# A change to a kernel

A Trainium2 kernel in Tile for eight cores. Each change is traced through the code before it is run; then its result is given, and at the end why.

## The inputs

From the reference program:

~~~python
D_MODEL = 1024
BATCH = 1
SEQ = 256
DEPTH = 2
N_MIXERS = 2
N_FOX = (DEPTH + 1) // 2
N_HGRN = DEPTH // 2
FOX_HEADS = 16
FOX_HEAD_DIM = D_MODEL // FOX_HEADS
FOX_BLOCK_Q = 128
HGRN_EXPAND = 128
HGRN_HEADS = D_MODEL // HGRN_EXPAND
HGRN_CHUNK = 64
D_FF = ((8 * D_MODEL // 3 + 127) // 128) * 128
N_SUB = 3
EPS = 1e-6
kernel_name = "fox_hgrn2_macaron_adaln_hybrid"
_drawn_inputs = setup_float32
def setup_float32(seed: int = 0) -> dict:
    key = jax.random.key(0)
    ks = jax.random.split(key, 16)
    D, F = D_MODEL, D_FF
    return {
        "x": _normal(ks[0], (BATCH, SEQ, D), 1.0),
        "c": _normal(ks[1], (BATCH, D), 1.0),
        "ada_w": _normal(ks[2], (DEPTH, D, N_SUB * 3 * D), D ** -0.5),
        "ada_b": _normal(ks[3], (DEPTH, N_SUB * 3 * D), 0.02),
        "norm_g": 1.0 + _normal(ks[4], (DEPTH, N_SUB, D), 0.02),
        "ffn_w_up": _normal(ks[5], (DEPTH, 2, D, 2 * F), D ** -0.5),
        "ffn_w_down": _normal(ks[6], (DEPTH, 2, F, D), F ** -0.5),
        "fox_w_in": _normal(ks[7], (N_FOX, D, 4 * D + FOX_HEADS), D ** -0.5),
        "fox_b_f": 2.0 + _normal(ks[8], (N_FOX, FOX_HEADS), 0.5),
        "fox_w_out": _normal(ks[9], (N_FOX, D, D), D ** -0.5),
        "hgrn_w_in": _normal(ks[10], (N_HGRN, D, 4 * D), D ** -0.5),
        "hgrn_norm_g": 1.0 + _normal(ks[11], (N_HGRN, D), 0.02),
        "hgrn_w_out": _normal(ks[12], (N_HGRN, D, D), D ** -0.5),
        "hgrn_lb_logits": _normal(ks[13], (DEPTH, D), 0.5),
        "final_norm_g": 1.0 + _normal(ks[14], (D,), 0.02),
    }
def setup_float32(seed=0):
    import zlib
    import numpy as np
    out = dict(_drawn_inputs(seed))
    spreads = {}
    factors = {}
    for name, (base, spread) in spreads.items():
        noise = np.random.default_rng([zlib.crc32(name.encode()), seed]).standard_normal(out[name].shape)
        drawn = base * np.exp(spread * noise) if base else spread * noise
        out[name] = __import__('jax').numpy.asarray(drawn.astype(out[name].dtype))
    for name, factor in factors.items():
        out[name] = (out[name] * factor).astype(out[name].dtype)
    return out
def setup_inputs():
    return {k: jnp.asarray(v).astype(jnp.bfloat16) for k, v in setup_float32(0).items()}
~~~

## The kernel

This version passes the check below. Parts that the changes do not touch are left out, as marked.

~~~python
import numpy as np
import ml_dtypes
from concourse import mybir, bass
from concourse.tile import TileContext
BF = mybir.dt.bfloat16
F32 = mybir.dt.float32
F32R = mybir.dt.float32r
AF = mybir.ActivationFunctionType
OP = mybir.AluOpType
AX = mybir.AxisListType
ALL8 = ("core_a", "core_b", "hbm")
EPS = 1e-6
FT = [128, 128, 96]
def input_shard_spec():
    return {
        "x": (None, None, ALL8),
        "c": (None, ALL8),
        "ada_w": (None, ALL8, None),
        "norm_g": (None, None, ALL8),
        "ffn_w_down": (None, None, ALL8, None),
        "fox_b_f": (None, ALL8),
        "fox_w_out": (None, ALL8, None),
# ... lines 23 to 27 left out
def _tables():
    bf = ml_dtypes.bfloat16
    i = np.arange(128)
    ident = np.eye(128, dtype=np.float32)
# ... lines 32 to 36 left out
    for l in range(7):
        B = 2 ** (l + 1)
# ... lines 39 to 53 left out
def kernel(tc: TileContext, ins: dict, outs: list) -> None:
# ... lines 55 to 57 left out
    ins = {k: v[tuple(slice(None) for _ in v.shape)] for k, v in ins.items()}
# ... lines 59 to 61 left out
    V, S, G, P, SP = nc.vector, nc.scalar, nc.gpsimd, nc.tensor, nc.sync
# ... lines 63 to 74 left out
    with pool_cm as sb, ps_cm as ps, man:
        def T(shape, dt, name, bufs=1, tag=None):
            return sb.tile(shape, dt, name=name, tag=tag or name, bufs=bufs)
        def PS(shape, tag, dt=F32):
            return ps.tile(shape, dt, name=tag, tag=tag, bufs={"up": 3, "y": 2, "sm": 3}[tag])
# ... lines 80 to 84 left out
        w_hq = T([128, 8, 2, 128], BF, "whq")
        w_hv = T([128, 8, 2, 128], BF, "whv")
        w_ho = T([128, 1024], BF, "who")
        tabA = T([128, 4, 128], BF, "tabA")
        tabB = T([128, 9, 128], F32R, "tabB")
        tabBb = T([128, 9, 128], BF, "tabBb")
        tabC = T([128, 8, 128], BF, "tabC")
        ident, tri, stri, cmask = (tabA[:, k, :] for k in range(4))
# ... lines 93 to 95 left out
        u_rc = [u_b[s % 2] for s in range(7)]
        a_rc = [a_b[s % 2] for s in range(6)]
        s_rc = [s_b[s % 2] for s in range(7)]
# ... lines 99 to 101 left out
        def load(dst, src, pace=0):
            i = SP.dma_start(out=dst, in_=src)
            if pace and len(last_dma) >= pace:
                tc.add_manual_dep(
                    i.ins,
                    last_dma[-pace].ins.name,
                    mybir.DependencyInfo(mybir.DependencyClass.Sync, mybir.DependencyReason.DATA),
                    reason="pace",
                )
            last_dma.append(i)
        def pslice(w):
            return bass.ds(pid * w, w)
        ada_t = {}
        def load_ada(s):
            t = T([128, 3072], BF, f"ada{s}", bufs=3, tag="ada")
            ada_t[s] = t
            l, sub = divmod(s, 3)
            for hf in range(4):
                load(
                    t[:, hf * 768 : (hf + 1) * 768],
                    ins["ada_w"][l, :, sub * 3072 + hf * 768 : sub * 3072 + (hf + 1) * 768],
                    pace=PACE[0],
                )
        def load_up(n):
            l, e = divmod(n, 2)
            src = ins["ffn_w_up"][l, e].rearrange("(k p) f -> p k f", p=128)
            for kk in range(4):
                for j in range(2):
                    load(
                        w_up[n][:, kk * 2 : kk * 2 + 2, j, :],
                        src[:, kk * 2 : kk * 2 + 2, bass.ds(pid * 352 + j * 2816, 352)],
                        pace=PACE[0],
                    )
        def load_dn(n):
            l, e = divmod(n, 2)
            for i in range(3):
                load(w_dn[n][: FT[i], i, :], ins["ffn_w_down"][l, e, i * 128 : i * 128 + FT[i], :], pace=PACE[0])
        def load_fox():
            src = ins["fox_w_in"][0].rearrange("(k p) f -> p k f", p=128)
            for dst, j in ((w_fq[:, :, 0, :], 0), (w_fq[:, :, 1, :], 1), (w_fv[:, :, 0:128], 2), (w_fq[:, :, 2, :], 3)):
                for kk in range(2):
                    r = slice(kk * 4, kk * 4 + 4)
                    load(dst[:, r, :], src[:, r, bass.ds(pid * 128 + j * 1024, 128)], pace=PACE[0])
            load(w_fv[:, :, 128:130], src[:, :, bass.ds(pid * 2 + 4096, 2)], pace=PACE[0])
            load(w_fo[:], ins["fox_w_out"][0], pace=PACE[0])
        def load_hgrn():
            src = ins["hgrn_w_in"][0].rearrange("(k p) f -> p k f", p=128)
            for dst, j in ((w_hq[:, :, 0, :], 0), (w_hv[:, :, 0, :], 1), (w_hv[:, :, 1, :], 2), (w_hq[:, :, 1, :], 3)):
                for kk in range(2):
                    r = slice(kk * 4, kk * 4 + 4)
                    load(dst[:, r, :], src[:, r, bass.ds(pid * 128 + j * 1024, 128)], pace=PACE[0])
            load(w_ho[:], ins["hgrn_w_out"][0], pace=PACE[0])
        PACE = [0]
# ... lines 155 to 160 left out
        S.dma_start(out=ccol[:], in_=ins["c"].rearrange("o p -> p o"))
        S.dma_start(out=xin[:], in_=ins["x"][0].rearrange("(h t) d -> t h d", h=2))
        S.dma_start(out=tabA[:].rearrange("p a b -> p (a b)"), in_=d_a[:, :])
        S.dma_start(out=rows[18:24, :], in_=ins["norm_g"].rearrange("l s d -> (l s) d"))
        S.dma_start(out=rows2[2:4, :], in_=ins["hgrn_lb_logits"])
        S.dma_start(out=rows2[0:1, :], in_=ins["final_norm_g"].rearrange("(o d) -> o d", o=1))
        S.dma_start(out=rows2[1:2, :], in_=ins["hgrn_norm_g"])
# ... lines 168 to 183 left out
        load_ada(4)
        load(tabC[:].rearrange("p a b -> p (a b)"), d_c[:, :], pace=PACE[0])
        load_hgrn()
        load_ada(5)
        load_up(3)
        load_dn(3)
        with tc.collective(replica_groups=[list(range(8))], shared_outs=shared, sems=48) as cc:
            sem_i = [0]
            def send(dst, src, acquire, **kw):
                sem = cc.sems[sem_i[0]]
                sem_i[0] += 1
                inc = cc.remote_dma_broadcast_einops(dst, src, remote_sem=sem, **kw)
                cc.wait_inc(sem, inc, acquire=[acquire])
            AG = "R p f -> S p R f"
            A2A = "R p S f -> S p R f"
            SSP = "R p f -> S (R p) f"
# ... lines 200 to 202 left out
            V.memset(ones128[:], 1.0 / 128)
            ones8 = T([8, 128], F32, "ones8")
            V.memset(ones8[:], 1.0 / 1024)
            onesr = T([128, 128], F32R, "onesr")
            V.memset(onesr[:].bitcast(F32), 1.0)
            mhalf = T([128, 1], F32, "mhalf")
            V.memset(mhalf[:], -0.5)
            epsc = T([128, 1], F32, "epsc")
            V.memset(epsc[:], EPS)
            xT = T([128, 2, 128], F32, "xT")
            cond = T([128, 1], BF, "cond")
            ce = T([128, 1], F32, "ce")
            S.activation(ce[:], ccol[:], AF.Exp, scale=-1.0)
            V.tensor_scalar(ce[:], ce[:], 1.0, None, OP.add)
            V.reciprocal(ce[:], ce[:])
            V.tensor_tensor(cond[:], ccol[:], ce[:], OP.mult)
            cols = T([128, 24], F32, "cols")
            cols2 = T([128, 4], F32, "cols2")
            px = PS([128, 2, 128], "up", BF)
            for h in range(2):
                P.transpose(px[:, h, :], xin[:, h, :], ident)
            V.tensor_copy(xT[:], px[:])
            gp = [T([128, 1], F32, f"gp{s}") for s in range(6)]
            gate = [T([128, 1], F32, f"gate{s}") for s in range(6)]
            shf = [T([128, 1], F32, f"shf{s}") for s in range(6)]
            def mods_mm(s):
                pm = PS([128, 24], "sm")
                for j in range(3):
                    for b in range(8):
                        k = j * 8 + b
                        P.matmul(
                            pm[:, k : k + 1], ada_t[s][:, k * 128 : (k + 1) * 128], cond[:], start=True, stop=True
                        )
                ms = T([128, 8, 3], F32, "msend", bufs=2)
                S.activation(ms[:].rearrange("p b j -> p j b"), pm[:].rearrange("p (j b) -> p j b", j=3), AF.Copy)
                send(m_rc[s][:], ms[:], m_rc[s][:], rearrange=A2A)
            def mods_fin(s):
                mod = T([128, 3], F32, "mod", bufs=2)
                V.tensor_reduce(mod[:], m_rc[s][:].rearrange("p r j -> p j r"), AX.X, OP.add)
                V.tensor_tensor(mod[:], mod[:], cols[:, s * 3 : s * 3 + 3], OP.add)
                V.tensor_scalar(gp[s][:], mod[:, 1:2], 1.0, cols[:, 18 + s : 19 + s], OP.add, OP.mult)
                V.tensor_scalar(gate[s][:], mod[:, 2:3], 1.0 if s in (1, 4) else 0.5, None, OP.mult)
                V.tensor_copy(shf[s][:], mod[:, 0:1])
            idf = T([128, 128], F32, "idf")
            G.tensor_copy(idf[:], ident)
            lb = T([128, 1], F32, "lb")
            oml = T([128, 1], F32, "oml")
            lnoml = T([128, 1], F32, "lnoml")
            lbrow = T([128, 128], F32, "lbrow")
            def lb_setup():
                pr = PS([128, 4], "sm", BF)
                P.transpose(pr[:], rows2[:], tabA[0:4, 0, 0:4])
                V.tensor_copy(cols2[:], pr[:])
                lbt = T([128, 4], F32, "lbt")
                V.tensor_tensor(lbt[:, 0:1], cols2[:, 2:3], cols2[:, 3:4], OP.max)
                V.tensor_scalar(lbt[:, 1:3], cols2[:, 2:4], lbt[:, 0:1], None, OP.subtract)
                S.activation(lbt[:, 1:3], lbt[:, 1:3], AF.Exp)
                V.tensor_tensor(lbt[:, 3:4], lbt[:, 1:2], lbt[:, 2:3], OP.add)
                V.reciprocal(lbt[:, 3:4], lbt[:, 3:4])
                V.tensor_tensor(lb[:], lbt[:, 2:3], lbt[:, 3:4], OP.mult)
                V.tensor_tensor(oml[:], lbt[:, 1:2], lbt[:, 3:4], OP.mult)
                S.activation(lnoml[:], oml[:], AF.Ln)
                lbB = T([128, 128], F32, "lbB")
                V.tensor_copy(lbB[:], lb[:].to_broadcast([128, 128]))
                return lbB
            def lb_setup2(lbB):
                plb = PS([128, 128], "sm")
                P.matmul(plb[:], lbB[:], idf[:], start=True, stop=True)
                V.tensor_copy(lbrow[:], plb[:])
            def norm_send(s, h):
                u = T([128, 129], BF, "u", bufs=4)
                if s < 6:
                    V.tensor_scalar(u[:, 0:128], xT[:, h, :], gp[s][:], None, OP.mult)
                    n = 128
                    if h == 0:
                        V.tensor_copy(u[:, 128:129], shf[s][:])
                        n = 129
                    send(u_rc[s][h][:, :, 0:n], u[:, 0:n], u_rc[s][h][:], repeat=AG)
                else:
                    V.tensor_scalar(u[:, 0:128], xT[:, h, :], cols2[:, 0:1], None, OP.mult)
                    pt = PS([128, 128], "sm", BF)
                    P.transpose(pt[:], u[:, 0:128], ident)
                    ut = T([128, 128], BF, "ut", bufs=2)
                    V.tensor_copy(ut[:], pt[:])
                    send(u_rc[s][h][:, :, 0:128], ut[:], u_rc[s][h][:], repeat=AG)
            def norm_sq(s, h):
                sq = T([128, 128], BF, "sq", bufs=4)
                S.activation(sq[:], xT[:, h, :], AF.Square)
                sqs[s, h] = sq
            sqs = {}
            def ss_send(s, h):
                sq = sqs[s, h]
                pq = PS([1, 128], "sm")
                P.matmul(pq[:], onesb[:, 0:1], sq[:], start=True, stop=True)
                ss = T([1, 128], F32, "ss", bufs=4)
                S.activation(ss[:], pq[:], AF.Copy)
                send(s_rc[s][h][:], ss[:], s_rc[s][h][:], repeat=SSP)
            def reduce_x(s, h):
                py = PS([128, 128], "sm")
                for r in range(8):
                    P.matmul(py[:], ident, a_rc[s][h][:, r, :], start=r == 0, stop=r == 7)
                V.scalar_tensor_tensor(xT[:, h, :], py[:], gate[s][:], xT[:, h, :], OP.mult, OP.add)
            def Ra(s, h):
                if s > 0:
                    reduce_x(s - 1, h)
                norm_send(s, h)
                norm_sq(s, h)
            def R(s, h):
                Ra(s, h)
                ss_send(s, h)
            def rstd_c(s, h):
                pm = PS([128, 1], "sm")
                P.matmul(pm[:], s_rc[s][h][:], ones8[:, 0:1], start=True, stop=True)
                r0 = T([128, 1], F32, "rstd0", bufs=2)
                V.tensor_scalar(r0[:], pm[:], EPS, None, OP.add)
                r = T([128, 1], F32, "rstdc", bufs=2)
                G.tensor_tensor(r[:], r0[:], mhalf[:], OP.pow)
                dg = T([128, 128], F32R, "rdiag", bufs=2)
                S.activation(dg[:], idf[:], AF.Copy, scale=r[:, 0:1])
                return r, dg
            def rstd_b(dg):
                pm = PS([128, 128], "sm")
                P.matmul(pm[:], onesr[:], dg[:], start=True, stop=True)
                r = T([128, 128], F32, "rstd", bufs=2)
                S.activation(r[:], pm[:], AF.Copy)
                return r
            bias_u = {}
            def U(s, h, n, hook, pre, post):
                hid = T([128, 3, 128], BF, "hid", bufs=2)
                N = 129 if h == 0 else 128
                urc = u_rc[s][h]
                pus = []
                def mm(i, j):
                    nf = FT[i]
                    if j == 0:
                        pus.append(PS([128, 2, 129], "up"))
                    for k in range(8):
                        P.matmul(
                            pus[i][:nf, j, 0:N],
                            w_up[n][:, k, j, i * 128 : i * 128 + nf],
                            urc[:, k, 0:N],
                            start=k == 0,
                            stop=k == 7,
                        )
# ... lines 347 to 361 left out
                def act2(i):
                    nf = FT[i]
                    t, sl = ts[i]
                    V.scalar_tensor_tensor(
                        hid[:nf, i, :], t[:nf, 1, :], bias_u[i][:nf, 1:2], sl[:nf], OP.add, OP.mult
                    )
# ... lines 368 to 409 left out
                return hid
            def D(s, h, parts, scale=None):
                ys = T([128, 8, 128], BF, "ys", bufs=2)
                py = [PS([128, 4, 128], "y") for _ in range(2)]
                for i, (w, a) in enumerate(parts):
                    for q in range(2):
                        for j in range(4):
                            c0 = (q * 4 + j) * 128
                            P.matmul(
                                py[q][:, j, :],
                                w[:, c0 : c0 + 128],
                                a,
                                start=i == 0 and j == 0,
                                stop=i == len(parts) - 1,
                                skip_group_check=True,
                            )
                if scale is not None:
                    sc = scale[:].unsqueeze(1).to_broadcast([128, 4, 128])
                    V.tensor_tensor(ys[:, 0:4, :], py[0][:], sc, OP.mult)
                    V.tensor_tensor(ys[:, 4:8, :], py[1][:], sc, OP.mult)
                else:
                    S.activation(ys[:, 0:4, :], py[0][:], AF.Copy)
                    V.tensor_copy(ys[:, 4:8, :], py[1][:])
                send(a_rc[s][h][:], ys[:], a_rc[s][h][:], rearrange=A2A)
            def ffn(s, h, n, hook, pre=None, post=None):
                hid = U(s, h, n, hook, pre, post)
                D(s, h, [(w_dn[n][: FT[i], i, :], hid[: FT[i], i, :]) for i in range(3)])
            def bias_tok(urc, w, width, extra=None):
                pb = PS([1, width], "sm")
                for k in range(8):
                    P.matmul(pb[:], urc[:, k, 128:129], w(k), start=k == 0, stop=k == 7 and extra is None)
                if extra is not None:
                    P.matmul(pb[:], onesb[0:1, 0:1], extra, start=False, stop=True)
                row = T([1, width], F32R, f"brow{width}")
                S.activation(row[:], pb[:], AF.Copy)
                return row
            def bias_tok2(row, width):
                pb = PS([128, width], "sm")
                P.matmul(pb[:], onesr[0:1, :], row[:], start=True, stop=True)
                bt = T([128, width], F32, f"btok{width}")
                S.activation(bt[:], pb[:], AF.Copy)
                return bt
            def feat(pf, i, urc, h, w):
                N = 129 if h == 0 else 128
                for k in range(8):
                    P.matmul(pf[:, i, 0:N], w(k), urc[:, k, 0:N], start=k == 0, stop=k == 7)
            def sigm(o, z):
                S.activation(o, z, AF.Exp, scale=-1.0)
                S.activation(o, o, AF.Ln, bias=1.0)
                S.activation(o, o, AF.Exp, scale=-1.0)
            fx = {}
            def fox1(s, h, hook):
                urc = u_rc[s][h]
                if h == 0:
# ... lines 464 to 504 left out
                if h == 0:
                    S.activation(b3[:, 2:3], pf[:, 2, 128:129], AF.Copy)
                vt = T([128, 128], BF, f"fv{h}")
                V.scalar_tensor_tensor(vt[:], pt[:, 0:128], rc[:], bt[:, 0:128], OP.mult, OP.add)
                fx["v", h] = vt
                V.tensor_tensor(t3[:, 2], pf[:, 2, 0:128], rb[:], OP.mult)
                fx["k", h] = 128 * (h + 1)
                sg = T([128, 128], F32, "fsg", bufs=2)
                fx["a", h] = t3, qT, sg
            def fox2(s, h):
                K = fx["k", h]
                t3, qT, sg = fx["a", h]
                b3, kT = fx["b3"], fx["kT"]
                sc = [PS([128, 256], "up") for _ in range(2)]
                for hd in range(2):
                    r0 = hd * 64
                    P.matmul(
                        sc[hd][:, 0:K], qT[r0 : r0 + 64, :], kT[r0 : r0 + 64, 0:K], start=True, stop=False,
                        skip_group_check=True,
                    )
                mx = T([128, 2], F32, "fmx", bufs=2)
                for hd in range(2):
                    P.matmul(sc[hd][:, K - 128 : K], ident, cmask, start=False, stop=False, skip_group_check=True)
                    for b in range(h + 1):
                        for m in range(2):
                            P.matmul(
                                sc[hd][:, b * 128 : b * 128 + 128],
                                fx["z", b][:, m, hd : hd + 1].to_broadcast([128, 128]),
                                tri if b == h else stri,
                                start=False,
                                stop=m == 1,
                                skip_group_check=True,
                            )
                    V.tensor_reduce(mx[:, hd : hd + 1], sc[hd][:, 0:K], AX.X, OP.max)
                V.tensor_scalar(mx[:], mx[:], -0.125, None, OP.mult)
                pr = T([128, 2, 256], BF, "fp", bufs=2)
                rs = T([128, 2], F32, "frs", bufs=2)
                for hd in range(2):
                    S.activation(
                        pr[:, hd, 0:K], sc[hd][:, 0:K], AF.Exp, bias=mx[:, hd : hd + 1], scale=0.125,
                        accum_out=rs[:, hd : hd + 1],
                    )
                fx["e", h] = pr, rs
            def fox2b(s, h):
                K = fx["k", h]
                pr, rs = fx["e", h]
                t3, qT, sg = fx["a", h]
                b3 = fx["b3"]
                V.reciprocal(rs[:], rs[:])
                pn = T([128, 2, 256], BF, "fpn", bufs=2)
                for hd in range(2):
                    V.tensor_scalar(pn[:, hd, 0:K], pr[:, hd, 0:K], rs[:, hd : hd + 1], None, OP.mult)
                zg = T([128, 128], F32, "fzg", bufs=2)
                V.tensor_scalar(zg[:], t3[:, 2, :], b3[:, 2:3], -40.0, OP.add, OP.max)
                sigm(sg[:], zg[:])
                fx["p", h] = pn, sg
            def fox3a(s, h):
                K = fx["k", h]
                pn, sg = fx["p", h]
                pT = T([128, 2, 2, 128], BF, "fpT", bufs=2)
                for hd in range(2):
                    pp = PS([128, 2, 128], "sm", BF)
                    for b in range(h + 1):
                        P.transpose(pp[:, b, :], pn[:, hd, b * 128 : b * 128 + 128], ident)
                    (S.copy if hd else V.tensor_copy)(pT[:, hd, 0 : h + 1, :], pp[:, 0 : h + 1, :])
                fx["pT", h] = pT
            def fox3b(s, h):
                pT = fx["pT", h]
                pn, sg = fx["p", h]
                po = PS([128, 128], "up")
                for hd in range(2):
                    r0 = hd * 64
                    for b in range(h + 1):
                        P.matmul(
                            po[r0 : r0 + 64, :], fx["v", b][:, r0 : r0 + 64], pT[:, hd, b, :], start=b == 0, stop=b == h,
                            skip_group_check=True,
                        )
                og = T([128, 128], BF, "fog", bufs=2)
                V.tensor_tensor(og[:], po[:], sg[:], OP.mult)
                fx["og", h] = og
            def fox3c(s, h):
                D(s, h, [(w_fo[:], fx["og", h][:])])
            hg = {}
            def hg1p(s, h, hook):
                urc = u_rc[s][h]
                wv = lambda k: w_hv[:, k].rearrange("p a b -> p (a b)")
                if h == 0:
                    S.preload_act_table_set("natural_log_exp_and_others")
                rc, dg = rstd_c(s, h)
                if h == 0:
                    row = bias_tok(urc, wv, 256)
                pz = PS([128, 256], "up")
                for k in range(8):
                    P.matmul(pz[:], urc[:, k, 0:128], wv(k), start=k == 0, stop=k == 7)
                pf = PS([128, 3, 129], "up")
                if h == 0:
                    hg["bt"] = bias_tok2(row, 256)
                feat(pf, 0, urc, h, lambda k: w_hq[:, k, 0, :])
                if hook:
                    hook[0]()
                rb = rstd_b(dg)
                feat(pf, 1, urc, h, lambda k: w_hv[:, k, 0, :])
                if hook:
                    hook[1]()
                feat(pf, 2, urc, h, lambda k: w_hq[:, k, 1, :])
                hg["p", h] = pz, pf, rc, rb
            def hg1e(s, h):
                pz, pf, rc, rb = hg["p", h]
                zt = T([128, 256], F32, "hzt", bufs=2)
                V.scalar_tensor_tensor(zt[:], pz[:], rc[:], hg["bt"][:], OP.mult, OP.add)
                e = T([128, 256], F32, "he", bufs=2)
                V.tensor_scalar(e[:], zt[:], -40.0, None, OP.max)
                S.activation(e[:], e[:], AF.Exp, scale=-1.0)
                f = T([128, 128], F32, "hf", bufs=2)
                V.tensor_tensor(f[:], e[:, 0:128], lbrow[:], OP.mult)
                S.activation(e[:], e[:], AF.Ln, bias=1.0)
                S.activation(f[:], f[:], AF.Ln, bias=1.0)
                L = T([128, 128], F32R, "hL", bufs=2)
                V.tensor_tensor(L[:], f[:], e[:, 0:128], OP.subtract)
                S.activation(e[:, 128:256], e[:, 128:256], AF.Exp, scale=-1.0)
                vt = T([128, 128], BF, f"hv{h}")
                V.tensor_tensor(vt[:], zt[:, 128:256], e[:, 128:256], OP.mult)
                hg["v", h] = vt
                if h == 0:
                    b3 = T([128, 3], F32, "hb3")
                    S.activation(b3[:], pf[:, :, 128], AF.Copy)
                    hg["b3"] = b3
                b3 = hg["b3"]
                t3 = T([128, 3, 128], F32, "t3", bufs=2)
                V.tensor_tensor(t3[:], pf[:, :, 0:128], rb[:].unsqueeze(1).to_broadcast([128, 3, 128]), OP.mult)
                qT = T([128, 128], BF, "hqT", bufs=2)
                kT = T([128, 128], BF, "hkT", bufs=2)
                ek = T([128, 128], F32, "hek", bufs=2)
                V.tensor_scalar(ek[:], t3[:, 1, :], b3[:, 1:2], 40.0, OP.add, OP.min)
                S.activation(ek[:], ek[:], AF.Exp)
                S.activation(ek[:], ek[:], AF.Ln, bias=1.0)
                S.activation(kT[:], ek[:], AF.Exp, bias=lnoml[:, 0:1], scale=-1.0)
                S.activation(qT[:], t3[:, 0, :], AF.Identity, bias=b3[:, 0:1])
                zg = T([128, 128], F32, "hzg", bufs=2)
                eg = T([128, 128], F32, "heg", bufs=2)
                V.tensor_scalar(zg[:], t3[:, 2, :], b3[:, 2:3], None, OP.add)
                V.tensor_scalar(eg[:], zg[:], -40.0, None, OP.max)
                hg["a", h] = L, kT, qT, zg, eg
            def hg2(s, h):
                L, kT, qT, zg, eg = hg["a", h]
                E = T([128, 8, 128], BF, "hE", bufs=2)
                for q in range(2):
                    pe = PS([128, 4, 128], "y")
                    if q == 0 or h == 0:
                        P.matmul(
                            pe[:].rearrange("p a b -> p (a b)"),
                            L[:],
                            tabB[:, q * 4 : q * 4 + 4, :].rearrange("p a b -> p (a b)"),
                            start=True,
                            stop=True,
                        )
                    else:
                        P.matmul(
                            pe[:, 0:3].rearrange("p a b -> p (a b)"),
                            L[:],
                            tabB[:, 4:7, :].rearrange("p a b -> p (a b)"),
                            start=True,
                            stop=True,
                        )
                        P.matmul(pe[:, 3], L[:], tabB[:, 8, :], start=True, stop=True)
                    S.activation(E[:, q * 4 : q * 4 + 4, :], pe[:], AF.Exp)
                EK = T([128, 8, 128], BF, "hEK", bufs=2)
                EQ = T([128, 8, 128], BF, "hEQ", bufs=2)
                kb = kT[:].unsqueeze(1)
                qb = qT[:].unsqueeze(1)
                nk, nq = (4, 3) if h == 0 else (3, 4)
                V.tensor_tensor(EK[:, 0:4], E[:, 0:4], kb.to_broadcast([128, 4, 128]), OP.mult)
                V.tensor_tensor(EQ[:, 0:4], E[:, 0:4], qb.to_broadcast([128, 4, 128]), OP.mult)
                V.tensor_tensor(EK[:, 4 : 4 + nk], E[:, 4 : 4 + nk], kb.to_broadcast([128, nk, 128]), OP.mult)
                V.tensor_tensor(EQ[:, 4 : 4 + nq], E[:, 4 : 4 + nq], qb.to_broadcast([128, nq, 128]), OP.mult)
                hg["e", h] = EK, EQ
            def hg3(s, h):
                L, kT, qT, zg, eg = hg["a", h]
                EK, EQ = hg["e", h]
                Am = T([128, 8, 128], BF, "hAm", bufs=2)
                for q in range(2):
                    pa = PS([128, 4, 128], "up")
                    for i in range(4):
                        l = q * 4 + i
                        lk, rq = (EK[:, l, :], EQ[:, l, :]) if l < 7 else (kT[:], qT[:])
                        P.matmul(pa[:, i, :], lk, rq, start=True, stop=True)
                    V.tensor_tensor(Am[:, q * 4 : q * 4 + 4], pa[:], tabC[:, q * 4 : q * 4 + 4, :], OP.mult)
                if h == 0:
                    hg["KC"] = EK
                else:
                    pc = PS([128, 128], "sm")
                    P.matmul(pc[:], hg["KC"][:, 7, :], EQ[:, 7, :], start=True, stop=True)
                    Ac = T([128, 128], BF, "hAc")
                    S.activation(Ac[:], pc[:], AF.Copy)
                    hg["Ac"] = Ac
                hg["m", h] = Am
                sigm(eg[:], eg[:])
                V.scalar_tensor_tensor(eg[:], zg[:], cols2[:, 1:2], eg[:], OP.mult, OP.mult)
            def hg4(s, h, hook):
                eg = hg["a", h][4]
                Am = hg["m", h]
                vt = hg["v", h]
                po = PS([128, 128], "sm")
                for l in range(8):
                    P.matmul(po[:], vt[:], Am[:, l, :], start=l == 0, stop=l == 7 and h == 0)
                if h == 1:
                    P.matmul(po[:], hg["v", 0][:], hg["Ac"][:], start=False, stop=True)
                og = T([128, 128], BF, "hog", bufs=2)
                V.tensor_tensor(og[:], po[:], eg[:], OP.mult)
                osq = T([128, 128], BF, "hosq", bufs=2)
                S.activation(osq[:], po[:], AF.Square)
                if hook:
                    hook[0]()
                pn = PS([128, 128], "sm")
                P.matmul(pn[:], ones128[:], osq[:], start=True, stop=True)
                rs = T([128, 128], F32, "hrs", bufs=2)
                S.activation(rs[:], pn[:], AF.Ln, bias=epsc[:, 0:1])
                S.activation(rs[:], rs[:], AF.Exp, scale=-0.5)
                D(s, h, [(w_ho[:], og[:])], rs)
                if hook:
                    hook[1]()
            def final(h):
                rc, _ = rstd_c(6, h)
                o = T([128, 8, 128], BF, "ofin", bufs=2)
                V.tensor_scalar(o[:], u_rc[6][h][:, :, 0:128], rc[:], None, OP.mult)
                SP.dma_start(out=out[0, h * 128 : h * 128 + 128, :], in_=o[:].rearrange("p a b -> p (a b)"))
            norm_sq(0, 0)
            norm_sq(0, 1)
            ss_send(0, 0)
            ss_send(0, 1)
            mods_mm(0)
            lb_setup2(lb_setup())
            S.preload_act_table_set("silu_and_others")
            pr = PS([128, 24], "sm", BF)
            P.transpose(pr[:], rows[:], tabA[0:24, 0, 0:24])
            V.tensor_copy(cols[:], pr[:])
            mods_fin(0)
            norm_send(0, 0)
            norm_send(0, 1)
            def hooks(s, h):
                return (lambda: Ra(s, h), lambda: ss_send(s, h))
            def run_ffn(s, n):
                ffn(s, 0, n, hooks(s, 1) if s else None, post=(lambda: mods_mm(s + 1)) if s < 5 else None)
                if s == 2:
                    for q in range(3):
                        S.activation(tabB[:, q * 3 : q * 3 + 3], tabBb[:, q * 3 : q * 3 + 3], AF.Copy)
                ffn(s, 1, n, hooks(s + 1, 0), pre=(lambda: mods_fin(s + 1)) if s < 5 else None)
            def run_fox(s):
                hk = hooks(s, 1)
                nx = hooks(s + 1, 0)
                fox1(s, 0, hk + (lambda: None,))
                fox2(s, 0)
                mods_mm(s + 1)
                fox2b(s, 0)
                fox1(s, 1, [lambda: fox3a(s, 0), lambda: fox3b(s, 0), lambda: fox3c(s, 0)])
                mods_fin(s + 1)
                fox2(s, 1)
                nx[0]()
                fox2b(s, 1)
                nx[1]()
                fox3a(s, 1)
                fox3b(s, 1)
                fox3c(s, 1)
            def run_hgrn(s):
                hg1p(s, 0, hooks(s, 1))
                hg1e(s, 0)
                mods_mm(s + 1)
                hg1p(s, 1, None)
                hg2(s, 0)
                hg1e(s, 1)
                hg3(s, 0)
                hg2(s, 1)
                hg4(s, 0, None)
                hg3(s, 1)
                mods_fin(s + 1)
                hg4(s, 1, hooks(s + 1, 0))
            run_ffn(0, 0)
            run_fox(1)
            run_ffn(2, 1)
            run_ffn(3, 2)
            run_hgrn(4)
            run_ffn(5, 3)
            R(6, 1)
            final(0)
            final(1)
~~~

## The check

Each version is built for the chip and then run in the instruction-level simulator with its race detector on. The run must end, and the outputs must be finite and agree with the reference within bounds. A version can fail by a data race, a semaphore race, a deadlock, NaN or inf, wrong values, a read of memory that it has not written, or a refusal by the build. The simulator fills memory that was never written with NaN and refuses most reads of bytes that still belong to an earlier tile. Tile gives a tile its slot at its first write; tiles of one tag take their slots in the order in which the code first writes them, while other ready work may be reordered; a deadlock over slots is found when the kernel is built.

## Change 1, to the kernel above

~~~diff
--- before.py
+++ after.py
@@ -249,10 +249,11 @@
             oml = T([128, 1], F32, "oml")
             lnoml = T([128, 1], F32, "lnoml")
             lbrow = T([128, 128], F32, "lbrow")
-            def lb_setup():
+            def lb_setup0():
                 pr = PS([128, 4], "sm", BF)
                 P.transpose(pr[:], rows2[:], tabA[0:4, 0, 0:4])
                 V.tensor_copy(cols2[:], pr[:])
+            def lb_setup():
                 lbt = T([128, 4], F32, "lbt")
                 V.tensor_tensor(lbt[:, 0:1], cols2[:, 2:3], cols2[:, 3:4], OP.max)
                 V.tensor_scalar(lbt[:, 1:3], cols2[:, 2:4], lbt[:, 0:1], None, OP.subtract)
@@ -585,9 +586,10 @@
             def fox3c(s, h):
                 D(s, h, [(w_fo[:], fx["og", h][:])])
             hg = {}
-            def hg1p(s, h, hook):
+            def wv(k):
+                return w_hv[:, k].rearrange("p a b -> p (a b)")
+            def hg_tok(s, h):
                 urc = u_rc[s][h]
-                wv = lambda k: w_hv[:, k].rearrange("p a b -> p (a b)")
                 if h == 0:
                     S.preload_act_table_set("natural_log_exp_and_others")
                 rc, dg = rstd_c(s, h)
@@ -596,151 +598,180 @@
                 pz = PS([128, 256], "up")
                 for k in range(8):
                     P.matmul(pz[:], urc[:, k, 0:128], wv(k), start=k == 0, stop=k == 7)
-                pf = PS([128, 3, 129], "up")
                 if h == 0:
                     hg["bt"] = bias_tok2(row, 256)
+                hg["pz", h] = pz, rc, dg
+            def hg_feat(s, h, hook):
+                urc = u_rc[s][h]
+                pf = PS([128, 2, 129], "up")
                 feat(pf, 0, urc, h, lambda k: w_hq[:, k, 0, :])
                 if hook:
                     hook[0]()
-                rb = rstd_b(dg)
-                feat(pf, 1, urc, h, lambda k: w_hv[:, k, 0, :])
+                hg["rb", h] = rstd_b(hg["pz", h][2])
+                feat(pf, 1, urc, h, lambda k: w_hq[:, k, 1, :])
                 if hook:
                     hook[1]()
-                feat(pf, 2, urc, h, lambda k: w_hq[:, k, 1, :])
-                hg["p", h] = pz, pf, rc, rb
-            def hg1e(s, h):
-                pz, pf, rc, rb = hg["p", h]
-                zt = T([128, 256], F32, "hzt", bufs=2)
-                V.scalar_tensor_tensor(zt[:], pz[:], rc[:], hg["bt"][:], OP.mult, OP.add)
-                e = T([128, 256], F32, "he", bufs=2)
-                V.tensor_scalar(e[:], zt[:], -40.0, None, OP.max)
-                S.activation(e[:], e[:], AF.Exp, scale=-1.0)
+                hg["pf", h] = pf
+            def hg_a1(h):
+                pz, rc, _ = hg["pz", h]
+                zc = T([128, 128], F32, "hzc", bufs=2)
+                V.scalar_tensor_tensor(zc[:], pz[:, 0:128], rc[:], hg["bt"][:, 0:128], OP.mult, OP.add)
+                V.tensor_scalar(zc[:], zc[:], -40.0, None, OP.max)
+                e = T([128, 128], F32, "he", bufs=2)
+                S.activation(e[:], zc[:], AF.Exp, scale=-1.0)
+                zv = T([128, 128], F32, "hzv", bufs=2)
+                V.scalar_tensor_tensor(zv[:], pz[:, 128:256], rc[:], hg["bt"][:, 128:256], OP.mult, OP.add)
+                hg["a1", h] = zc, e
+                hg["zv", h] = zv
+            def hg_a2(h):
+                zc, e = hg["a1", h]
                 f = T([128, 128], F32, "hf", bufs=2)
-                V.tensor_tensor(f[:], e[:, 0:128], lbrow[:], OP.mult)
+                V.tensor_tensor(f[:], e[:], lbrow[:], OP.mult)
                 S.activation(e[:], e[:], AF.Ln, bias=1.0)
                 S.activation(f[:], f[:], AF.Ln, bias=1.0)
+                V.tensor_tensor(zc[:], zc[:], e[:], OP.add)
                 L = T([128, 128], F32R, "hL", bufs=2)
-                V.tensor_tensor(L[:], f[:], e[:, 0:128], OP.subtract)
-                S.activation(e[:, 128:256], e[:, 128:256], AF.Exp, scale=-1.0)
-                vt = T([128, 128], BF, f"hv{h}")
-                V.tensor_tensor(vt[:], zt[:, 128:256], e[:, 128:256], OP.mult)
-                hg["v", h] = vt
-                if h == 0:
-                    b3 = T([128, 3], F32, "hb3")
-                    S.activation(b3[:], pf[:, :, 128], AF.Copy)
-                    hg["b3"] = b3
-                b3 = hg["b3"]
-                t3 = T([128, 3, 128], F32, "t3", bufs=2)
-                V.tensor_tensor(t3[:], pf[:, :, 0:128], rb[:].unsqueeze(1).to_broadcast([128, 3, 128]), OP.mult)
-                qT = T([128, 128], BF, "hqT", bufs=2)
-                kT = T([128, 128], BF, "hkT", bufs=2)
-                ek = T([128, 128], F32, "hek", bufs=2)
-                V.tensor_scalar(ek[:], t3[:, 1, :], b3[:, 1:2], 40.0, OP.add, OP.min)
-                S.activation(ek[:], ek[:], AF.Exp)
-                S.activation(ek[:], ek[:], AF.Ln, bias=1.0)
-                S.activation(kT[:], ek[:], AF.Exp, bias=lnoml[:, 0:1], scale=-1.0)
-                S.activation(qT[:], t3[:, 0, :], AF.Identity, bias=b3[:, 0:1])
-                zg = T([128, 128], F32, "hzg", bufs=2)
-                eg = T([128, 128], F32, "heg", bufs=2)
-                V.tensor_scalar(zg[:], t3[:, 2, :], b3[:, 2:3], None, OP.add)
-                V.tensor_scalar(eg[:], zg[:], -40.0, None, OP.max)
-                hg["a", h] = L, kT, qT, zg, eg
-            def hg2(s, h):
-                L, kT, qT, zg, eg = hg["a", h]
-                E = T([128, 8, 128], BF, "hE", bufs=2)
+                V.tensor_tensor(L[:], f[:], e[:], OP.subtract)
+                kt = T([128, 128], BF, "hkt", bufs=2)
+                S.activation(kt[:], zc[:], AF.Exp, scale=-1.0)
+                hg["a2", h] = L, kt
+            def hg_b1(h):
+                L, kt = hg["a2", h]
+                pes = [PS([128, 4, 128], "y") for _ in range(2)]
+                pk = PS([128, 128], "sm", BF)
+                P.transpose(pk[:], kt[:], ident)
                 for q in range(2):
-                    pe = PS([128, 4, 128], "y")
+                    o = pes[q][:].rearrange("p a b -> p (a b)")
                     if q == 0 or h == 0:
                         P.matmul(
-                            pe[:].rearrange("p a b -> p (a b)"),
-                            L[:],
-                            tabB[:, q * 4 : q * 4 + 4, :].rearrange("p a b -> p (a b)"),
-                            start=True,
-                            stop=True,
+                            o, L[:], tabB[:, q * 4 : q * 4 + 4, :].rearrange("p a b -> p (a b)"), start=True, stop=True
                         )
                     else:
                         P.matmul(
-                            pe[:, 0:3].rearrange("p a b -> p (a b)"),
-                            L[:],
-                            tabB[:, 4:7, :].rearrange("p a b -> p (a b)"),
-                            start=True,
-                            stop=True,
+                            o[:, 0:384], L[:], tabB[:, 4:7, :].rearrange("p a b -> p (a b)"), start=True, stop=True
                         )
-                        P.matmul(pe[:, 3], L[:], tabB[:, 8, :], start=True, stop=True)
-                    S.activation(E[:, q * 4 : q * 4 + 4, :], pe[:], AF.Exp)
-                EK = T([128, 8, 128], BF, "hEK", bufs=2)
-                EQ = T([128, 8, 128], BF, "hEQ", bufs=2)
-                kb = kT[:].unsqueeze(1)
-                qb = qT[:].unsqueeze(1)
-                nk, nq = (4, 3) if h == 0 else (3, 4)
-                V.tensor_tensor(EK[:, 0:4], E[:, 0:4], kb.to_broadcast([128, 4, 128]), OP.mult)
-                V.tensor_tensor(EQ[:, 0:4], E[:, 0:4], qb.to_broadcast([128, 4, 128]), OP.mult)
-                V.tensor_tensor(EK[:, 4 : 4 + nk], E[:, 4 : 4 + nk], kb.to_broadcast([128, nk, 128]), OP.mult)
-                V.tensor_tensor(EQ[:, 4 : 4 + nq], E[:, 4 : 4 + nq], qb.to_broadcast([128, nq, 128]), OP.mult)
-                hg["e", h] = EK, EQ
-            def hg3(s, h):
-                L, kT, qT, zg, eg = hg["a", h]
+                        P.matmul(o[:, 384:512], L[:], tabB[:, 8, :], start=True, stop=True)
+                hg["b1", h] = pes, pk
+            def hg_b2(h):
+                pes, pk = hg["b1", h]
+                kT = T([128, 128], BF, "hkT", bufs=2)
+                S.activation(kT[:], pk[:], AF.Copy, scale=oml[:, 0:1])
+                E = T([128, 8, 128], BF, "hE", bufs=2)
+                for q in range(2):
+                    S.activation(E[:, q * 4 : q * 4 + 4, :], pes[q][:], AF.Exp)
+                hg["b2", h] = kT, E
+            def hg_c(h):
+                pf, rb = hg["pf", h], hg["rb", h]
+                if h == 0:
+                    b3 = T([128, 2], F32, "hb3")
+                    V.tensor_copy(b3[:], pf[:, :, 128])
+                    hg["b3"] = b3
+                b3 = hg["b3"]
+                t2 = T([128, 2, 128], F32, "ht2", bufs=2)
+                V.tensor_tensor(t2[:], pf[:, :, 0:128], rb[:].unsqueeze(1).to_broadcast([128, 2, 128]), OP.mult)
+                qT = T([128, 128], BF, "hqT", bufs=2)
+                V.tensor_scalar(qT[:], t2[:, 0, :], b3[:, 0:1], None, OP.add)
+                hg["q", h] = qT, t2
+            def hg_e(h, q):
+                kT, E = hg["b2", h]
+                qT, t2 = hg["q", h]
+                if q == 0:
+                    hg["e", h] = T([128, 8, 128], BF, "hEK", bufs=2), T([128, 8, 128], BF, "hEQ", bufs=2)
                 EK, EQ = hg["e", h]
-                Am = T([128, 8, 128], BF, "hAm", bufs=2)
-                for q in range(2):
-                    pa = PS([128, 4, 128], "up")
-                    for i in range(4):
-                        l = q * 4 + i
-                        lk, rq = (EK[:, l, :], EQ[:, l, :]) if l < 7 else (kT[:], qT[:])
-                        P.matmul(pa[:, i, :], lk, rq, start=True, stop=True)
-                    V.tensor_tensor(Am[:, q * 4 : q * 4 + 4], pa[:], tabC[:, q * 4 : q * 4 + 4, :], OP.mult)
-                if h == 0:
-                    hg["KC"] = EK
-                else:
-                    pc = PS([128, 128], "sm")
-                    P.matmul(pc[:], hg["KC"][:, 7, :], EQ[:, 7, :], start=True, stop=True)
-                    Ac = T([128, 128], BF, "hAc")
-                    S.activation(Ac[:], pc[:], AF.Copy)
-                    hg["Ac"] = Ac
-                hg["m", h] = Am
+                nk, nq = (4, 4) if q == 0 else ((4, 3) if h == 0 else (3, 4))
+                a, b = q * 4, q * 4
+                V.tensor_tensor(
+                    EK[:, a : a + nk], E[:, a : a + nk], kT[:].unsqueeze(1).to_broadcast([128, nk, 128]), OP.mult
+                )
+                V.tensor_tensor(
+                    EQ[:, b : b + nq], E[:, b : b + nq], qT[:].unsqueeze(1).to_broadcast([128, nq, 128]), OP.mult
+                )
+            def hg_f1(h, q):
+                EK, EQ = hg["e", h]
+                kT, qT = hg["b2", h][0], hg["q", h][0]
+                pa = PS([128, 4, 128], "up")
+                for i in range(4):
+                    l = q * 4 + i
+                    lk, rq = (EK[:, l, :], EQ[:, l, :]) if l < 7 else (kT[:], qT[:])
+                    P.matmul(pa[:, i, :], lk, rq, start=True, stop=True)
+                if q == 0:
+                    hg["m", h] = T([128, 8, 128], BF, "hAm", bufs=2)
+                V.tensor_tensor(hg["m", h][:, q * 4 : q * 4 + 4], pa[:], tabC[:, q * 4 : q * 4 + 4, :], OP.mult)
+            def hg_f2():
+                pc = PS([128, 128], "sm")
+                P.matmul(pc[:], hg["e", 0][0][:, 7, :], hg["e", 1][1][:, 7, :], start=True, stop=True)
+                Ac = T([128, 128], BF, "hAc")
+                S.activation(Ac[:], pc[:], AF.Copy)
+                hg["Ac"] = Ac
+            def hg_v(h):
+                zv = hg["zv", h]
+                ev = T([128, 128], F32, "hev", bufs=2)
+                V.tensor_scalar(ev[:], zv[:], -40.0, None, OP.max)
+                sigm(ev[:], ev[:])
+                vt = T([128, 128], BF, f"hv{h}")
+                V.tensor_tensor(vt[:], zv[:], ev[:], OP.mult)
+                hg["v", h] = vt
+            def hg_g(h):
+                t2, b3 = hg["q", h][1], hg["b3"]
+                eg = T([128, 128], F32, "heg", bufs=2)
+                V.tensor_scalar(eg[:], t2[:, 1, :], b3[:, 1:2], -40.0, OP.add, OP.max)
                 sigm(eg[:], eg[:])
-                V.scalar_tensor_tensor(eg[:], zg[:], cols2[:, 1:2], eg[:], OP.mult, OP.mult)
-            def hg4(s, h, hook):
-                eg = hg["a", h][4]
-                Am = hg["m", h]
-                vt = hg["v", h]
+                zg = T([128, 128], F32, "hzg", bufs=2)
+                V.tensor_scalar(zg[:], t2[:, 1, :], b3[:, 1:2], cols2[:, 1:2], OP.add, OP.mult)
+                V.tensor_tensor(eg[:], zg[:], eg[:], OP.mult)
+                hg["g", h] = eg
+            def hg_o1(h):
+                Am, vt, eg = hg["m", h], hg["v", h], hg["g", h]
                 po = PS([128, 128], "sm")
+                if h == 1:
+                    P.matmul(po[:], hg["v", 0][:], hg["Ac"][:], start=True, stop=False)
                 for l in range(8):
-                    P.matmul(po[:], vt[:], Am[:, l, :], start=l == 0, stop=l == 7 and h == 0)
-                if h == 1:
-                    P.matmul(po[:], hg["v", 0][:], hg["Ac"][:], start=False, stop=True)
-                og = T([128, 128], BF, "hog", bufs=2)
-                V.tensor_tensor(og[:], po[:], eg[:], OP.mult)
+                    P.matmul(po[:], vt[:], Am[:, l, :], start=l == 0 and h == 0, stop=l == 7)
                 osq = T([128, 128], BF, "hosq", bufs=2)
                 S.activation(osq[:], po[:], AF.Square)
-                if hook:
-                    hook[0]()
+                og = T([128, 128], F32, "hog0", bufs=2)
+                V.tensor_tensor(og[:], po[:], eg[:], OP.mult)
+                hg["o", h] = osq, og
+            def hg_o2(s, h):
+                osq, og0 = hg["o", h]
                 pn = PS([128, 128], "sm")
                 P.matmul(pn[:], ones128[:], osq[:], start=True, stop=True)
                 rs = T([128, 128], F32, "hrs", bufs=2)
                 S.activation(rs[:], pn[:], AF.Ln, bias=epsc[:, 0:1])
                 S.activation(rs[:], rs[:], AF.Exp, scale=-0.5)
-                D(s, h, [(w_ho[:], og[:])], rs)
-                if hook:
-                    hook[1]()
+                og = T([128, 128], BF, "hog", bufs=2)
+                V.tensor_tensor(og[:], og0[:], rs[:], OP.mult)
+                hg["og", h] = og
+            def hg_o3(s, h):
+                D(s, h, [(w_ho[:], hg["og", h][:])])
             def final(h):
-                rc, _ = rstd_c(6, h)
+                pm = PS([128, 1], "sm")
+                P.matmul(pm[:], s_rc[6][h][:], ones8[:, 0:1], start=True, stop=True)
+                rc = T([128, 1], F32, "rstdf", bufs=2)
+                S.activation(rc[:], pm[:], AF.Ln, bias=epsc[:, 0:1])
+                S.activation(rc[:], rc[:], AF.Exp, scale=-0.5)
                 o = T([128, 8, 128], BF, "ofin", bufs=2)
-                V.tensor_scalar(o[:], u_rc[6][h][:, :, 0:128], rc[:], None, OP.mult)
-                SP.dma_start(out=out[0, h * 128 : h * 128 + 128, :], in_=o[:].rearrange("p a b -> p (a b)"))
+                V.tensor_scalar(o[:, 0:4], u_rc[6][h][:, 0:4, 0:128], rc[:], None, OP.mult)
+                S.activation(o[:, 4:8], u_rc[6][h][:, 4:8, 0:128], AF.Copy, scale=rc[:, 0:1])
+                for q in range(2):
+                    (SP if q == 0 else S).dma_start(
+                        out=out[0, h * 128 : h * 128 + 128, q * 512 : q * 512 + 512],
+                        in_=o[:, q * 4 : q * 4 + 4].rearrange("p a b -> p (a b)"),
+                    )
             norm_sq(0, 0)
             norm_sq(0, 1)
             ss_send(0, 0)
             ss_send(0, 1)
             mods_mm(0)
-            lb_setup2(lb_setup())
-            S.preload_act_table_set("silu_and_others")
+            lb_setup0()
             pr = PS([128, 24], "sm", BF)
             P.transpose(pr[:], rows[:], tabA[0:24, 0, 0:24])
             V.tensor_copy(cols[:], pr[:])
             mods_fin(0)
             norm_send(0, 0)
             norm_send(0, 1)
+            lbB = lb_setup()
+            S.preload_act_table_set("silu_and_others")
             def hooks(s, h):
                 return (lambda: Ra(s, h), lambda: ss_send(s, h))
             def run_ffn(s, n):
@@ -766,24 +797,53 @@
                 fox3b(s, 1)
                 fox3c(s, 1)
             def run_hgrn(s):
-                hg1p(s, 0, hooks(s, 1))
-                hg1e(s, 0)
+                nx = hooks(s + 1, 0)
+                hg_tok(s, 0)
+                hg_feat(s, 0, hooks(s, 1))
+                hg_a1(0)
+                hg_a2(0)
+                hg_b1(0)
+                hg_c(0)
+                hg_b2(0)
+                hg_tok(s, 1)
+                hg_feat(s, 1, None)
+                hg_e(0, 0)
+                hg_a1(1)
+                hg_e(0, 1)
+                hg_f1(0, 0)
+                hg_a2(1)
+                hg_f1(0, 1)
+                hg_v(0)
+                hg_b1(1)
                 mods_mm(s + 1)
-                hg1p(s, 1, None)
-                hg2(s, 0)
-                hg1e(s, 1)
-                hg3(s, 0)
-                hg2(s, 1)
-                hg4(s, 0, None)
-                hg3(s, 1)
+                hg_c(1)
+                hg_b2(1)
+                hg_g(0)
+                hg_e(1, 0)
+                hg_o1(0)
+                hg_e(1, 1)
+                hg_o2(s, 0)
+                hg_f1(1, 0)
+                hg_o3(s, 0)
+                hg_f1(1, 1)
+                hg_f2()
+                hg_v(1)
+                hg_g(1)
                 mods_fin(s + 1)
-                hg4(s, 1, hooks(s + 1, 0))
-            run_ffn(0, 0)
+                hg_o1(1)
+                nx[0]()
+                hg_o2(s, 1)
+                nx[1]()
+                hg_o3(s, 1)
+            ffn(0, 0, 0, None, post=lambda: mods_mm(1))
+            lb_setup2(lbB)
+            ffn(0, 1, 0, hooks(1, 0), pre=lambda: mods_fin(1))
             run_fox(1)
             run_ffn(2, 1)
             run_ffn(3, 2)
             run_hgrn(4)
             run_ffn(5, 3)
+            S.preload_act_table_set("natural_log_exp_and_others")
             R(6, 1)
             final(0)
             final(1)
~~~

### Trace

1. The hunks, in diff order.
 - `lb_setup0` takes the `rows2` transpose ("sm") and the `cols2` copy. `lb_setup` keeps the softmax part.
 - `hg1p` becomes `hg_tok` (`pz` in "up"; `rstd_c` and the bias in "sm") and `hg_feat` (`pf` shrinks to [128,2,129], "up").
 - `hg1e` becomes `hg_a1`, `hg_a2`, `hg_c`, `hg_v` and `hg_g`. `kT` now comes from a transpose `pk` ("sm", BF) in `hg_b1` and a scaled copy in `hg_b2`.
 - `hg2` and `hg3` become `hg_b1` (two "y" tiles), `hg_b2`, `hg_e`, `hg_f1` ("up") and `hg_f2` ("sm").
 - `hg4` becomes `hg_o1` to `hg_o3`. The norm scale moves in front of `w_ho`.
 - `final` gets its rstd by Ln and Exp, a split scale, and two output DMAs.
 - The prologue, `run_hgrn` and `run_ffn(0, 0)` are reordered. One table preload is added before `R(6, 1)`.

2. Prologue. Is `cols2` written before its readers? `lb_setup0()` runs first with `V.tensor_copy(cols2[:], pr[:])`; `lb_setup` follows after the `norm_send` calls. `lbB = lb_setup()` is filled there. `lb_setup2(lbB)` runs after `ffn(0, 0, ...)` and writes `lbrow`, first read in `hg_a2(0)` at s=4. `oml` is written in `lb_setup` and read in `hg_b2`. `lnoml` is written and no longer read, which harms nothing.

3. Replacing `run_ffn(0, 0)`. At s=0 the function gives hook None and post `mods_mm(1)`, then hooks(1,0) and pre `mods_fin(1)`. The three new lines give exactly these; `s == 2` is false at s=0. Only `plb` is put between, in "sm", with its reader directly behind.

4. "up" (3 slots) in `run_hgrn`.
 - First writes: pz0, pf0, pz1, pf1, pa(0,0), pa(0,1), pa(1,0), pa(1,1).
 - pf1 is the fourth and needs pz0 released. Its readers are both in `hg_a1(0)`, before `hg_tok(s, 1)`.
 - pa(0,0) needs pf0, whose readers are in `hg_c(0)`, earlier.
 - pa(0,1) needs pz1, read in `hg_a1(1)`, earlier.
 - pa(1,0) needs pf1, read in `hg_c(1)`, earlier. pa(1,1) needs pa(0,0), read inside `hg_f1(0, 0)`.
 No tile waits on a reader written after it.

5. "y" (2 slots): pes(0) two, pes(1) two, then `D(4,0)` two and `D(4,1)` two. pes(0) is read in `hg_b2(0)` before `hg_b1(1)`; pes(1) in `hg_b2(1)` before `hg_o3(s, 0)`. The copies in `D` free its tiles. No cycle.

6. "sm" (3 slots): pk0 stays open from `hg_b1(0)` to `hg_b2(0)` with only `hg_c(0)` between, which takes none. pk1 stays open across `mods_mm(s + 1)`, which takes one tile and reads it by its own activation. po is read by both users inside `hg_o1`. pn and pc are read at once. At most two unreleased tiles are needed at a time, so the order closes.

7. Values of L and kT. With zc = max(z, -40) and e = exp(-zc), f = e·lbrow, and L = ln(1+f) - ln(1+e), as before. Does updating `zc` in place spoil anything? `e` is taken from `zc` in `hg_a1`, before `V.tensor_tensor(zc[:], zc[:], e[:], OP.add)`. Then kt = exp(-(zc + ln(1+e))) = e/(1+e), which is 1 - sigmoid(zc). At zc=-40, e≈2.35e17, the logarithm is 40 and kt≈1; no infinity. The old path formed exp(lnoml - ln(1+exp z)) = oml·(1 - sigmoid z), the same quantity. `kt` has tokens on partitions; the transpose puts features there, so `scale=oml[:, 0:1]` applies per feature. Rounding kt to bf16 once more before the scale adds a bf16 step only.

8. Is `pk` legal? bf16 input, bf16 PSUM output, [128,128], unit step. The Trainium skill's PSUM page says transposes write the input dtype uncast, and that an even unit-step run starting on a 4-byte boundary lands each element at its own address. The pair layout holds here.

9. q and g features. `feat(pf, 1, ...)` now uses `w_hq[:, k, 1, :]`, formerly index 2, and `hg_g` uses `b3[:, 1:2]`, formerly column 2. `b3` copies `pf[:, :, 128]` at h=0, where N=129 wrote it. At h=1 only columns 0:128 are read. The second group's start clears the bits of the bank after group 0 has stopped, so finished data stays.
 `hg_g` gives (t2+b3)·cols2[:,1] times sigmoid of the clamped value, as before. Both pointer scalars are F32. `hg_v` gives zv·sigmoid(max(zv,-40)), the old formula.

10. `hg_e` and `hg_f1` indices. h=0: EK 0:4 and 4:8, EQ 0:4 and 4:7. h=1: EK 0:7, EQ 0:8. `hg_f1` uses l=0..6 and takes `kT, qT` at l=7. `hg_f2` reads EK of h=0 at 7 and EQ of h=1 at 7, both written. For h=1 `o[:, 0:384]` and `o[:, 384:512]` cover all 512 columns before the Exp. With two buffers for `hEK`, `hEQ`, `hE` and `hAm`, h=0 and h=1 never share a slot.

11. `hg_o1` accumulation. At h=1 the Ac product has start=True, then l=0..7 start=False with stop at l=7. At h=0 start is at l=0. `hg["Ac"]` comes from `hg_f2`, before `hg_o1(1)`. In `hg_v`, `vt` uses the tag of its own h and is written before each `hg_o1`; `hg_g(0)` also precedes `hg_o1(0)`.

12. Moving the norm scale. `ones128` makes rs identical on all partitions, varying by token. `w_ho` contracts features, so scaling `og` per token before it equals scaling its result. `osq` still comes from unscaled po. D then takes its unscaled branch. Sound apart from rounding.

13. Sends and remote reuse. The number of sends is unchanged: 6 m, 14 u, 14 s, 12 a = 46 of 48. Every core issues the same order. u_rc[6][0] overwrites u_rc[4][0]: does a remote core still read it? Its readers are bias, pz0 and pf0, and all feed og and `D(4,0)`. The sender reaches u_rc[6] through a_rc[5], u_rc[5] and a_rc[4] from every core, so those reads are complete. Dropping the feat on `w_hv` only removes a read. s_rc[4] feeds rc and dg, on the same chain. `nx[0]` waits for a_rc[4][0], sent in `hg_o3(s, 0)` earlier, so no cross-core cycle appears.

14. `final`. pm [128,1] is written by the matmul, then `bias=epsc` inside Ln and scale -0.5 give (mean+EPS)^-0.5. VectorE writes o[:, 0:4] and ScalarE o[:, 4:8], each from 128-column slices of u_rc. Each DMA reads its own half and writes separate columns q·512, together 1024. ACT may issue DMAs. Could the early preload put a wrong table under Silu? The Trainium skill says the back end puts a load before each activation that needs one, so placement costs time only.

15. Space: `ht2` +2048 B, `hev` +1024, `hog0` +1024, `hkt` +512, less `he` 1024 and `hek` 1024; `hzt` becomes `hzc` and `hzv` of equal size. About 2.5 KiB net per partition; the total cannot be formed from the printed lines.

16. Weighing. No fault was met. The riskiest new access is `kT` through `pk` and `oml`, closed by `S.activation(kT[:], pk[:], AF.Copy, scale=oml[:, 0:1])` behind the transpose, with `oml` set in the prologue. The next is the "up" rotation, closed by step 4. The forecast is a pass, with the unseen space total and unprinted lines as the remaining doubt.

Verdict before the run: it passes the check (chance of passing: 90 in 100).

### Result

The version passed the check.

## Why change 1 passed

A near version deadlocked:

~~~text
concourse.bass_interp.DeadlockException: Deadlock detected!
Tile up_1788 (needed by I-1789, InstMatmult from kernel.py::693) is waiting for a slot of tag 'up' (without tag= or offset=, a tile's tag is its name) of pool 'ps' (bufs=3); all of that tag's slots are held by up_1652, up_1747, up_1756.
If the tiles on a line above must be live at the same time, raise bufs= for their tag or give some of them another tag.
Core 0, ins I-1790, InstMatmult from kernel.py::693 deadlocked waiting for instruction I-1789, InstMatmult from kernel.py::693 to start in instruction I-1790
[cut]
~~~

From that version to this one:

~~~diff
--- before.py
+++ after.py
@@ -620,5 +620,8 @@
                 e = T([128, 128], F32, "he", bufs=2)
                 S.activation(e[:], zc[:], AF.Exp, scale=-1.0)
+                zv = T([128, 128], F32, "hzv", bufs=2)
+                V.scalar_tensor_tensor(zv[:], pz[:, 128:256], rc[:], hg["bt"][:, 128:256], OP.mult, OP.add)
                 hg["a1", h] = zc, e
+                hg["zv", h] = zv
             def hg_a2(h):
                 zc, e = hg["a1", h]
@@ -702,7 +705,5 @@
                 hg["Ac"] = Ac
             def hg_v(h):
-                pz, rc, _ = hg["pz", h]
-                zv = T([128, 128], F32, "hzv", bufs=2)
-                V.scalar_tensor_tensor(zv[:], pz[:, 128:256], rc[:], hg["bt"][:, 128:256], OP.mult, OP.add)
+                zv = hg["zv", h]
                 ev = T([128, 128], F32, "hev", bufs=2)
                 V.tensor_scalar(ev[:], zv[:], -40.0, None, OP.max)
~~~

The tightest place is the "up" tag, which has three slots (`bufs={"up": 3, ...}`). When `hg_f1(0, 0)` first writes its `pa`, the tiles already written in `run_hgrn` are pz0, pf0, pz1 and pf1. pf1 is still open, because its reader `hg_c(1)` comes later. pf0 is done in `hg_c(0)`. What keeps the kernel alive is that both halves of `pz` are read inside `hg_a1`: the new line `V.scalar_tensor_tensor(zv[:], pz[:, 128:256], ...)` stands beside the read of `pz[:, 0:128]`. `hg_a1(0)` and `hg_a1(1)` both run before `hg_f1(0, 0)`, so two slots are free.

In the near version that read stood in `hg_v`. `hg_v(0)` runs only after `hg_f1(0, 1)`, and `hg_v(1)` later still. pz0, pz1 and pf1 then hold all three slots while `pa` waits, and the reads that would release them stand behind it. The message names tag 'up' with bufs=3, held by up_1652, up_1747 and up_1756; these are likely pz0, pz1 and pf1. The waiting up_1788 is likely `pa`. The message does not print those names.

The rule, from the message: tiles of one tag that must be live together need as many slots.

The trace in hindsight. Step 4 decided it: it places both readers of pz in `hg_a1(0)` and the pz1 read in `hg_a1(1)`, ahead of the `pa` tiles. Its lines that tie a tile to the slot of one named earlier tile are false: "pf1 is the fourth and needs pz0 released", and likewise "pa(0,0) needs pf0" and the three lines like it for the later `pa` tiles. Any released slot serves, and pf0's readers in `hg_c(0)` already stand before `hg_feat(s, 1)`; in the near version pf1 likely got its slot while pz0 was still held. The conclusion is unaffected. The other figures recount: 6 + 14 + 14 + 12 = 46 sends, and 2560 B for the tiles that step 15 lists. That list leaves out `rstdf`, `hb3` and the `t3` tile that the hgrn stage no longer takes; whether fox shares its tag is not printed. The pass settles the open space total of step 15 and the doubt over unprinted lines for this build and simulation. The chip was not run.

To carry over. When a stage is split so that one PSUM tile gets readers in several later functions, count the tag's tiles still unread at each new first write, and check that some reader that frees a slot is written earlier.
